# A change to a kernel

A Trainium2 kernel in raw Bass. Each change is traced through the code before it is run; then its result is given, and at the end why.

## The inputs

From the reference program:

~~~python
D_MODEL = 1024
BATCH = 1
SEQ = 2048
DEPTH = 1
DEC_BATCH = 8
DEC_SEQ = 4
PAST_LEN = 2048
PAGE_SIZE = 128
W_GROUP = D_MODEL // 4
D_MIX = 4 * W_GROUP
N_HEADS = 4
HEAD_DIM = W_GROUP // N_HEADS
N_IN_COLS = 9 * W_GROUP
CONV_A = 4
CONV_B = 3
RGLRU_C = 8.0
POOL_WINDOWS = (2, 4, 8, 16)
POOL_BUF = max(POOL_WINDOWS) - 1
POOL_GROUP = W_GROUP // len(POOL_WINDOWS)
D_FF = 4 * D_MODEL
Q_BLOCK = 128
SB_BIAS_INIT = -7.0
ALPHA = (2.0 * DEPTH) ** 0.25
BETA = (8.0 * DEPTH) ** -0.25
LN_EPS = 1e-5
kernel_name = "hybrid_parallel_heads_decode_step"
~~~

The reference program's inputs, by name, type and shape:

~~~text
x_prompt: float32 [1, 2048, 1024]
x_sample: float32 [8, 4, 1024]
cache_k: float32 [1, 160, 128, 4, 64]
cache_v: float32 [1, 160, 128, 4, 64]
state_rglru_h: float32 [1, 8, 256]
state_conv_a: float32 [1, 8, 3, 256]
state_conv_b: float32 [1, 8, 2, 256]
state_pool: float32 [1, 8, 15, 256]
page_table: int32 [8, 16]
ln_in_g: float32 [1024]
ln_in_b: float32 [1024]
w_in: float32 [1, 1024, 2304]
conv_a_w: float32 [1, 4, 256]
conv_a_b: float32 [1, 256]
lru_wa: float32 [1, 4, 64, 64]
lru_ba: float32 [1, 256]
lru_wx: float32 [1, 4, 64, 64]
lru_bx: float32 [1, 256]
lru_lambda: float32 [1, 256]
conv_b_w: float32 [1, 3, 256]
sb_bias: float32 [1, 4]
pool_w: float32 [1, 4, 64, 64]
pool_scale: float32 [1, 256]
w_out: float32 [1, 1024, 1024]
ln1_g: float32 [1, 1024]
ln1_b: float32 [1, 1024]
w_ff1: float32 [1, 1024, 4096]
w_ff2: float32 [1, 4096, 1024]
ln2_g: float32 [1, 1024]
ln2_b: float32 [1, 1024]
~~~

## The kernel

This version passes the check below. Parts that the changes do not touch are left out, as marked.

~~~python
from contextlib import ExitStack, contextmanager
import numpy as np
import concourse.bass as bass
from concourse import mybir
F32 = mybir.dt.float32
F32R = mybir.dt.float32r
I32 = mybir.dt.int32
ACT = mybir.ActivationFunctionType
ALU = mybir.AluOpType
P = 128
D = 1024
KT = D // P
# ... lines 13 to 16 left out
BLK = 416
NB = TOK // BLK
ROW = 104
NR = BLK // ROW
NC_IN = 18
# ... lines 22 to 50 left out
XA, GA, XB, GB, GC, Q, K, V, XP = range(9)
ORDER = [(g, c) for g in (XA, GA, XB, GC, GB, XP, K, V, Q) for c in (0, 1)]
AT = {gc: n for n, gc in enumerate(ORDER)}
K0 = AT[K, 0]
# ... lines 55 to 61 left out
    a = SEQ + halo
    return tile[:, a:a + DECB * (halo + DECT)].rearrange("p (b t) -> p b t", b=DECB)
def new_of(tile):
    return tile[:, SEQ:TOK].rearrange("p (b t) -> p b t", b=DECB)
def ext_at(tile, halo):
    a = LASTW + halo
    return tile[:, a:a + DECB * (halo + DECT)].rearrange("p (b t) -> p b t", b=DECB)
def tile_of(t, k):
    return t[:, bass.ds(k, 1), :].rearrange("p o t -> p (o t)")
# ... lines 71 to 81 stand in the diff
    if r < 56:
        return "up", b, 3, r - 48
    if b < NB - 1 and r < 64:
        return "out", b + 1, 0, r - 56
    return "down", b, 3, r % 8
def tile_at(n):
# ... lines 88 to 93 stand in the diff
    p = 2 * i + q % 2
    if q < 2:
# ... lines 96 to 102 stand in the diff
FIRST = [SETS.index((c, h, c)) for c in range(CH) for h in range(NH)]
FINAL = [SETS.index((c, h, 0)) for c in range(CH) for h in range(NH)]
ALONE = 20
SLOTS = N_UNITS + 4
SHARE = (50, 50, SLOTS - ALONE - 100)
SLOT_AT = {}
for _b, _n in enumerate(SHARE):
    for _j in range(_n):
        SLOT_AT[base_of(_b) + 8 + _j] = ALONE + sum(SHARE[:_b]) + _j
ROWS2 = (1, 2, 4, 6)
KORD = (0, 1, 2, 3, 6, 7, 4, 5)
NEED = (4, 8, 12, 16, 16)
GRP = 4
# ... lines 116 to 136 stand in the diff
LASTW = SEQ - (NB - 1) * BLK
SUNITS = 2 * 4 * DECB
K_AT, V_AT = 10, 33
# ... lines 140 to 150 stand in the diff
def v_made(h, a):
    return 2 * a + h // 2
def v_tiles_done(tau):
    return len(V_AT_STEP) + len([t for t in V_AT_SLOT if t < tau])
TOPS = [t for t in range(N_UNITS) if SETS[t // 4][0] == SETS[t // 4][2]]
def unit(t):
    v, i = divmod(t, 4)
    c, h, a = SETS[v]
    return v, i, CHW if a < c else (i + 1) * P, a == c
def build(nc, x_all, w_all, pvec, lnp, rows2, gates_a, gates_x, poolw, sbh, sbr, masks, ident_d, ck, cv, ptab,
          st_h, st_a, st_b, st_p, y_out, kv_out, so_out):
    ctx = ExitStack()
    with ctx:
        def sb(name, shape, dt=F32, stack=ctx):
            return stack.enter_context(nc.sbuf_tensor(name, shape, dt))
        def sem(name):
            return ctx.enter_context(nc.semaphore(name))
        proj_d = nc.dram_tensor("proj_scratch", (NC_IN, P, TOK), F32, kind="Internal").ap()
        x1_d = nc.dram_tensor("x1_scratch", (KT, P, TOK), F32, kind="Internal").ap()
        vt_d = nc.dram_tensor("v_scratch", (CH, 2, P, 2, 4 * P), F32, kind="Internal").ap()
        y_d = nc.dram_tensor("mixed_scratch", (KT, P, TOK), F32, kind="Internal").ap()
        PS = ctx.enter_context(nc.psum_tensor("PS", [P, 8, 512], F32))
        ident = sb("ident", [P, P])
# ... lines 174 to 185 left out
        std = sb("std", [P, 4])
# ... lines 187 to 192 left out
        with ExitStack() as e1:
            xlate = sb("x_late", [P, NB - 2, 2, KT, BLK], F32R, e1)
            stage = sb("stage", [P, STG, BLK], F32, e1)
# ... lines 196 to 227 left out
        def x_hi(b):
            return xearly[:, b, 0, :, :] if b < 2 else xlate[:, b - 2, 0, :, :]
        def x_lo(b):
            return xearly[:, b, 1, :, :] if b < 2 else xlate[:, b - 2, 1, :, :]
# ... lines 232 to 236 left out
        def wp_hi(p):
            if p >= NC_IN:
                return w_hi(p - NC_IN)
            return wh[:, p_slot(p), :] if p_slot(p) < 2 else whp[p_slot(p) - 2][:, :]
        def wp_lo(p):
            if p >= NC_IN:
                return w_lo(p - NC_IN)
            return wl[:, p_slot(p), :] if p_slot(p) < 2 else wlp[p_slot(p) - 2][:, :]
        with ExitStack() as e:
            ah = sb("a_hi", [P, KT, BLK], F32R, e)
            al = sb("a_lo", [P, KT, BLK], F32R, e)
            xr = sb("x_residual", [P, KT, BLK], F32, e)
# ... lines 249 to 251 left out
            hf = sb("h_full", [P, 2, BLK], F32, e)
# ... lines 253 to 304 left out
        s_root = sem("root_tried")
# ... lines 306 to 308 left out
        s_pst, s_ev1 = sem("proj_step_done"), sem("proj_evacuated")
# ... lines 310 to 341 left out
        s_ylow, s_yc, s_yc_st = sem("y_low_made"), sem("y_head_made"), sem("y_head_stored")
        s_yin, s_yin2, s_x1in = sem("y_in"), sem("y_attention_in"), sem("x1_in")
        s_afree = sem("a_pair_used")
        s_yh, s_yl = sem("y_hi_made"), sem("y_lo_made")
        s_step, s_oev, s_ft = sem("step_done"), sem("outproj_evacuated"), sem("forward_transposed")
        s_r, s_hf, s_hh, s_hl = sem("relu_made"), sem("h_full_made"), sem("h_hi_made"), sem("h_lo_made")
        s_fev = sem("mlp_evacuated")
        s_xfa, s_xfd = sem("x_full_even_made"), sem("x_full_odd_made")
        s_row, s_out, s_so = sem("row_scaled"), sem("y_stored"), sem("state_stored")
# ... lines 351 to 356 stand in the diff
                for n in (2, 3):
                    eng.wait_ge(s_t1st[n], 16 * (NB - 1))
            if b == NB - 1 and i >= 2:
                eng.wait_ge(s_t1st[i - 2], 16 * NB)
                eng.wait_ge(other, b * KT + k - 3)
            elif b:
                eng.wait_ge(s_t1st[i], 16 * b)
                eng.wait_ge(other, (b - 1) * KT + k + 1)
        def wait_apart(eng, sem, value):
            eng.wait_ge(sem, value)
            eng.nop(nofuse=True)
# ... lines 368 to 399 left out
        def _(sp):
# ... lines 401 to 404 left out
            def load_raw(p):
                if p >= 2:
                    sp.wait_ge(s_wl, p - 1)
                sp.dma_start(raw[:, p % 2, :], w_all[AT[PORD[p]] if p < NC_IN else p]).then_inc(s_raw[p % 2], 16)
# ... lines 409 to 418 left out
            def store_stage(j):
                p, b = P_STEPS[j]
                g, c = PORD[p]
                dst = kv_out[2 * (g == V) + c] if g in (K, V) else proj_d[AT[g, c]]
                sp.wait_ge(s_ev1, j + 1)
                sp.dma_start(dst[:, b * BLK:(b + 1) * BLK], stage[:, j % STG, :]).then_inc(s_stg[j % STG], 16)
            load_rows(0)
            const(ident[:, :], ident_d)
# ... lines 427 to 464 left out
            def load_weights(n):
                sp.wait_ge(s_wl, n + (NC_IN - 1))
                sp.dma_start(raw[:, n % 2, :], w_all[tile_at(n)]).then_inc(s_raw[n % 2], 16)
            def stored(g, half, c):
                if c < 2:
                    for d in range(c * CHW // BLK, (c * CHW + CHW - 1) // BLK + 1):
                        j = P_AT[P_OF[g, half], d]
                        sp.wait_ge(s_stg[j % STG], 16 * (j // STG + 1))
            def load_q(w):
                c, h = divmod(w, NH)
                stored(Q, h // 2, c)
                rows = proj_d[AT[Q, h // 2], HD * (h % 2):HD * (h % 2) + HD, c * CHW:(c + 1) * CHW]
# ... lines 477 to 480 left out
            def load_k(v):
                c, h, a = SETS[v]
                stored(K, h // 2, a)
                rows = kv_out[h // 2, HD * (h % 2):HD * (h % 2) + HD, a * CHW:(a + 1) * CHW]
                if v:
                    sp.wait_ge(s_klo, v)
                for half in range(2):
                    sp.dma_start(kst[HD * half:HD * half + HD, :], rows).then_inc(s_kin2, 16)
            def load_v_rows(m):
                a, pair = divmod(m, 2)
# ... lines 491 to 496 stand in the diff
                sp.wait_ge(s_vlo, m + 1)
                tile = vmk[:, :, :, :].rearrange("p h j c -> p (h j c)").bitcast(F32)
                sp.dma_start(vt_d[m // 2, m % 2].rearrange("p h c -> p (h c)"), tile).then_inc(s_vts, 16)
            def load_v(v):
                c, h, a = SETS[v]
                sp.wait_ge(s_vts, 16 * (v_made(h, a) + 1))
                if v:
                    sp.wait_ge(s_av, v)
                sp.dma_start(vhl[:, :, :].rearrange("p j c -> p (j c)").bitcast(F32), vt_d[a, h // 2, :, h % 2]).then_inc(s_vin3, 16)
            def attention(tau):
# ... lines 507 to 516 left out
                if tau % 4 == 3 and (tau - 7) // 4 in FINAL:
                    w = FINAL.index((tau - 7) // 4)
                    c, h = divmod(w, NH)
# ... lines 520 to 523 left out
            def load_x1(b):
                if b:
                    sp.wait_ge(s_fev, (b - 1) * FT + KT)
                sp.dma_start(xr[:, :, :], x1_d[:, :, cols(b)].rearrange("k p t -> p k t")).then_inc(s_x1in, 16)
# ... lines 528 to 545 left out
            def sample_inputs():
                sp.wait_ge(s_yc_st, 16 * CH * NH)
                sp.wait_ge(s_pt, 16)
                for c in range(2):
                    for n, src in enumerate((proj_d[AT[Q, c]], kv_out[c], kv_out[2 + c])):
                        sp.dma_start(kqs[:, 2 * n + c, :], src[:, SEQ:TOK]).then_inc(s_kqs, 16)
            def sample_pages(u):
                if u == 0:
                    sp.wait_ge(s_bt, NB * KT + 4 * KT)
# ... lines 555 to 561 stand in the diff
                    for tau in p_taus(j, half):
                        if tau:
                            attention(tau)
                if j in V_AT_STEP:
                    store_v_tile(V_AT_STEP[j])
                store_stage(j)
                if j + 2 in V_AT_STEP:
# ... lines 569 to 575 stand in the diff
                    load_k(0)
                    load_y(0)
                if j == FIN_AT + 15:
                    load_x1(0)
            for u in range(STG):
                sp.wait_ge(s_stg[u], STORES[u])
            for m in s_t1st:
                sp.wait_ge(m, 16 * NB)
            sp.wait_ge(s_so, 16)
            load_y_attention(0)
# ... lines 586 to 592 stand in the diff
                            sample_pages(u)
# ... lines 594 to 604 stand in the diff
                if b < NB - 1:
                    if r == (20 if b < 3 else 28):
                        load_x1(b + 1)
                    if r == (40 if b < 3 else 50):
                        load_y(b + 1)
                    if r == 52:
                        load_y_attention(b + 1)
                if b == 3:
# ... lines 613 to 625 left out
        def _(pe):
            def turn_back(b, k):
# ... lines 628 to 632 left out
                for j in range(NR):
                    ins = pe.transpose(PS[:, 4 + k % 4, j * ROW:(j + 1) * ROW], x_rows(b)[0:ROW, j, k * P:(k + 1) * P],
                                       ident[0:ROW, 0:ROW])
                ins.then_inc(s_bt, 1)
            def project(j, amid=(), turned=()):
                p, b = P_STEPS[j]
                pe.wait_ge(s_wl, p + 1)
                if j >= 3:
                    pe.wait_ge(s_ev1, j - 2)
                out = PS[:, j % 3, 0:BLK]
                for k in range(KT):
# ... lines 644 to 651 left out
                    pe.matmul(out, w_h, x_hi(b)[:, k, :], start=(k == 0), stop=False)
                    pe.matmul(out, w_h, x_lo(b)[:, k, :], start=False, stop=False)
                    ins = pe.matmul(out, w_l, x_hi(b)[:, k, :], start=False, stop=(k == KT - 1))
                ins.then_inc(s_pst, 1)
# ... lines 656 to 690 left out
            def turn(t):
# ... lines 692 to 695 left out
                for j in range(w // P):
                    ins = pe.transpose(PS[:, 5 + 2 * (t % 2), j * P:(j + 1) * P], sP[:, t % 3, j * P:(j + 1) * P], ident[:, :])
                ins.then_inc(s_tr, 1)
            def turn_v(m):
# ... lines 700 to 702 left out
                for j in range(4):
                    ins = pe.transpose(PS[:, 4, j * P:(j + 1) * P], vmk[:, 0, j, :].bitcast(F32), ident[:, :])
# ... lines 705 to 731 left out
            def sample_new():
                pe.wait_ge(s_kqs, 96)
                for hp in range(2):
                    ins = pe.transpose(PS[0:SMP, 4, hp * P:(hp + 1) * P], kqs[:, 4 + hp, :], ident[:, :])
# ... lines 736 to 738 left out
                pe.wait_ge(s_yc, CH * NH)
# ... lines 740 to 746 left out
            def sample_turn(u):
# ... lines 748 to 752 left out
                for hp in range(2):
                    for g in range(4):
                        ins = pe.transpose(PS[:, 4 + 2 * (u % 2) + hp, g * P:(g + 1) * P],
                                           pg[:, u % RING, g * 2 * P + hp * P:g * 2 * P + (hp + 1) * P], ident[:, :])
# ... lines 757 to 767 left out
            def sample_w_turn(k):
# ... lines 769 to 773 left out
                if k == 0:
                    pe.transpose(PS[0:SMP, 5, 0:P], sS[:, PAST:PAST + SMP], ident[:, :])
                for j in range(4):
                    t = 4 * (3 - k) + j
                    ins = pe.transpose(PS[:, 4 + 2 * (k % 2), j * P:(j + 1) * P], sS[:, t * P:(t + 1) * P], ident[:, :])
                ins.then_inc(s_wsT, 1)
            def sample_values(m):
                b, c = divmod(m, 4)
# ... lines 782 to 814 left out
                    sample_w_turn(r - (K_AT + 19))
                m = 2 * (r - 1 - V_AT) + half
                if 0 <= m < 32:
                    sample_values(m)
                if half == 1 and r - V_AT >= 3 and (r - V_AT - 3) % 2 == 0 and (r - V_AT - 3) // 2 < DECB:
                    sample_pairs((r - V_AT - 3) // 2)
            def free_bank(n):
                kind, b, q, i = step_at(n)
                if kind == "up":
# ... lines 824 to 829 stand in the diff
                kind, b, q, i = step_at(n)
                if 0 in groups:
# ... lines 832 to 844 stand in the diff
                        elif kind == "up" and q == 0:
                            pe.wait_ge(s_xl, (NB + b) * KT + k + 1)
                        elif kind == "out" and g % 2 == 0:
                            pe.wait_ge(s_yl, b * 4 + g // 2 + 1)
                    w_h, w_l = w_hi(n)[:, k * P:(k + 1) * P], w_lo(n)[:, k * P:(k + 1) * P]
                    pe.matmul(out, w_h, mh_[:, k, :], start=(g == 0), stop=False)
                    pe.matmul(out, w_h, ml_[:, k, :], start=False, stop=False)
                    ins = pe.matmul(out, w_l, mh_[:, k, :], start=False, stop=(g == KT - 1))
                    if kind == "up" and q == 3 and i == KT - 1 and b < NB - 1 and g in (1, 3, 5):
                        ins.then_inc(s_afree, 1)
                if KT - 1 in groups:
                    ins.then_inc(s_step, 1)
            def forward(src, e, j, lnb):
                for k in range(KT):
                    bank = 4 + 2 * (j % 2) + k // 4
                    ins = pe.transpose(PS[0:ROW, bank, (k % 4) * P:(k % 4 + 1) * P], src[:, k, j * ROW:(j + 1) * ROW], ident[:, :])
                ins.then_inc(s_ft, 1)
            def first_half(src):
                for j in range(NR):
                    for k in range(4):
                        ins = pe.transpose(PS[0:ROW, 4 + j, k * P:(k + 1) * P], src[:, k, j * ROW:(j + 1) * ROW], ident[:, :])
                    ins.then_inc(s_fh, 1)
            def second_half(src, done):
                for j in range(NR):
                    pe.wait_ge(s_fc, done + j + 1)
                    for k in range(4):
                        ins = pe.transpose(PS[0:ROW, 4 + j, k * P:(k + 1) * P], src[:, 4 + k, j * ROW:(j + 1) * ROW], ident[:, :])
                    ins.then_inc(s_ft, 1)
            def norm1_row(b, j):
                if j == 0:
                    pe.wait_ge(s_oev, (b + 1) * KT)
# ... lines 876 to 879 left out
                forward(xr, 0, j, 0)
            def norm1_back(b, ks):
                for k in ks:
                    if b == 0 and k < 4:
                        pe.wait_ge(s_natd, NR)
                        pe.wait_ge(s_nat, NATB + k + 1)
                    if b and k == 0:
                        pe.wait_ge(s_nat, NATB + b * NR + NR)
                    if k >= 4:
                        pe.wait_ge(s_xfd if k % 2 else s_xfa, XFB + b * 4 + (k - 4) // 2 + 1)
                    for j in range(NR):
                        ins = pe.transpose(PS[:, 4 + k % 4, j * ROW:(j + 1) * ROW], nat3[0:ROW, j, k * P:(k + 1) * P],
                                           ident[0:ROW, 0:ROW])
                    ins.then_inc(s_bt, 1)
            def norm2_row(b, j):
                if j == 0:
                    pe.wait_ge(s_fev, (b + 1) * FT)
                if j >= 2:
                    pe.wait_ge(s_row, b * NR + j - 1)
                forward(acc, 0, j, 0)
            pe.wait_ge(s_const, CONST_ALL)
            for j in range(NB * GRP, N_P):
                if j - 1 in A_AT:
# ... lines 903 to 909 stand in the diff
                    turn_v(V_AT_STEP[j])
# ... lines 911 to 927 stand in the diff
                if b >= 0:
                    if b < NB - 1 and r in (65, 67):
                        if r == 65 and b < len(SHARE):
                            attention_paused(ALONE + sum(SHARE[:b + 1]))
                        norm1_row(b + 1, r - 65)
                        norm1_row(b + 1, r - 64)
                    if b < NB - 1 and r in (69, 70, 71):
                        norm1_back(b + 1, (2 * r - 138, 2 * r - 137))
                    if b >= 1 and r == 0:
                        norm1_back(b, (6, 7))
# ... lines 938 to 949 left out
                elif n > 1:
                    dense(n)
            pe.wait_ge(s_fev, NB * FT)
            second_half(acc, NR)
        @block.scalar
        def _(act):
            own = Tally(act, s_act)
            def split_hi(p):
# ... lines 958 to 964 stand in the diff
                act.activation(dst, src, ACT.Identity, bias=nmr[0:ROW, col:col + 1], scale=rstd[0:ROW, col:col + 1]).then_inc(s_nat, 1)
            def block_std(b):
                act.wait_ge(s_ve, b + 1)
                act.activation(std[0:ROW, :], var[0:ROW, :], ACT.Sqrt).then_inc(s_std, 1)
            def block_norm(b):
                act.wait_ge(s_nmr, b + 1)
                for j in (0, 2):
                    row = x_rows(b)[0:ROW, j, :]
                    act.activation(row, row, ACT.Identity, bias=nmr[0:ROW, j:j + 1], scale=rstd[0:ROW, j:j + 1]).then_inc(s_nat, 2)
            def block_back(b, ks):
                for k in ks:
# ... lines 976 to 983 left out
                    act.activation(x_hi(b)[:, k, :], x_full(b, k), ACT.Copy).then_inc(s_xh, 1)
            def put_out(j):
                act.wait_ge(s_pst, j + 1)
                if j >= STG:
                    act.wait_ge(s_stg[j % STG], 16 * (j // STG))
                act.activation(stage[:, j % STG, :], PS[:, j % 3, 0:BLK], ACT.Copy).then_inc(s_ev1, 1)
            act.wait_ge(s_mzero, 1)
            act.activation(std[0:ROW, :], gsel[0:ROW, 0, 0, 0:NR], ACT.Sqrt).then_inc(s_root, 1)
            wait_apart(act, s_root, 1)
# ... lines 993 to 1017 left out
            def a_act(n):
                c, b = divmod(n, NB)
# ... lines 1020 to 1028 left out
                act.activation(aq[:, :], ar[:, :], ACT.Sqrt)
                act.wait_ge(s_ain[n % 2], A_IN[n])
                act.activation(ag[:, n % 2, :], ag[:, n % 2, :], ACT.Gelu_apprx_tanh).then_inc(s_aact, 1)
            def d_act(n):
# ... lines 1033 to 1035 left out
                act.activation(d6[:, :], PS[:, 5, 0:BLK], ACT.Copy, bias=0.0, scale=pv[:, n // NB, PSC:PSC + 1]).then_inc(s_dev, 1)
            def round_q(w):
# ... lines 1038 to 1040 left out
                act.activation(qs[:, w % 2, :], qst[:, :], ACT.Copy).then_inc(s_qhi, 1)
            def round_k(v):
                act.wait_ge(s_kin2, 32 * (v + 1))
                if v >= 2:
                    act.wait_ge(s_z, 4 * (v - 1))
                act.activation(khl[:, v % 2, 0, :], kst[:, :], ACT.Copy).then_inc(s_khi, 1)
            def round_v(m):
                act.wait_ge(s_vtr, m + 1)
                act.activation(vmk[:, :, :, 0:HD], PS[:, 4, :].rearrange("p (j h d) -> p h j d", h=2, d=HD), ACT.Copy).then_inc(s_vhi, 1)
            def sigmoids(t):
# ... lines 1051 to 1056 stand in the diff
                if t >= 5:
                    act.wait_ge(s_w, t - 4)
                    act.wait_ge(s_car, t)
                act.activation(nP[:, t % 5, 0:w], PS[:, 6, 0:w], ACT.Sigmoid, scale=-HD ** -0.5, bias=nbias_h[:, h:h + 1]).then_inc(s_sn, 1)
            def round_w(t):
                v, i, w, top = unit(t)
                act.wait_ge(s_tr, t + 1)
                if i == 0 and v:
                    act.wait_ge(s_av, v)
                nj = w // P
                act.activation(wth[:, 0:nj, i * P:(i + 1) * P], PS[:, 5 + 2 * (t % 2), 0:w].rearrange("p (j q) -> p j q", q=P),
                               ACT.Copy).then_inc(s_wth, 1)
            def low_part(w):
# ... lines 1070 to 1072 left out
                act.activation(ytm[:, :], PS[HD:P, 3, :], ACT.Copy).then_inc(s_ylow, 1)
# ... lines 1074 to 1086 left out
            def hi_ahead(n):
                if n >= N_STEPS:
                    return
                if n >= 3:
                    act.wait_ge(s_step, n - 2)
                act.wait_ge(s_raw[n % 2], 16 * (NC_IN // 2 + 1 + n // 2))
                act.activation(w_hi(n), raw[:, n % 2, :], ACT.Copy).then_inc(s_wh, 1)
            def hidden(n):
                kind, b, q, i = step_at(n)
                f = b * FT + q * KT + i
# ... lines 1097 to 1107 stand in the diff
                if b:
                    if g < 3:
                        act.wait_ge(s_afree, (b - 1) * 3 + g + 1)
                    else:
                        act.wait_ge(s_step, base_of(b - 1) + 56)
                act.activation(ah[:, k:k + 2, :], yin[:, k:k + 2, :], ACT.Copy).then_inc(s_yh, 1)
            def row_std(e):
                j = e % NR
                act.wait_ge(s_ve, NB + e + 1)
                act.activation(std[0:ROW, j:j + 1], var[0:ROW, j:j + 1], ACT.Sqrt).then_inc(s_std, 1)
# ... lines 1118 to 1124 left out
            def half_copies(done):
                for j in range(NR):
                    act.wait_ge(s_fh, done + j + 1)
                    act.activation(nat3[0:ROW, j, 0:512], PS[0:ROW, 4 + j, :], ACT.Copy).then_inc(s_fc, 1)
            def half_norms(e, n1):
                act.wait_ge(s_ve, NB + e + NR)
                act.activation(std[0:ROW, :], var[0:ROW, :], ACT.Sqrt).then_inc(s_std, NR)
# ... lines 1132 to 1140 left out
            def norm1_back(b, ks):
                for k in ks:
                    if k % 2 == 0:
                        act.wait_ge(s_bt, (NB + b) * KT + k + 1)
                        act.activation(xr[:, k, :], PS[:, 4 + k % 4, 0:BLK], ACT.Identity, bias=ln_gb[:, 3, k:k + 1],
                                       scale=ln_gb[:, 2, k:k + 1]).then_inc(s_xfa, 1)
                        wait_apart(act, s_xfa, XFB + b * 4 + k // 2 + 1)
                    else:
                        act.wait_ge(s_xfd, XFB + b * 4 + k // 2 + 1)
                    act.activation(ah[:, k, :], xr[:, k, :], ACT.Copy).then_inc(s_xh, 1)
            def norm2_std(b, j):
                row_std(NR * min(2 * b + 2, 2 * NB - 1) + j)
            def z_low(e):
# ... lines 1154 to 1162 left out
                act.activation(zlow[HD * half:HD * half + HD, 0:w], PS[HD - HD * half:P - HD * half, 3, at_:at_ + w], ACT.Copy).then_inc(s_zlow, 1)
# ... lines 1164 to 1169 left out
            def pages_hi(u):
# ... lines 1171 to 1178 left out
                act.activation(ghl[:, u % 2, 0, :], src, ACT.Copy).then_inc(s_ghi, 1)
            def sample_w_hi(k):
                act.wait_ge(s_wsT, k + 1)
                if k == 0:
                    act.activation(wnw[:, :, 0:16], PS[0:SMP, 5, 0:P].rearrange("p (b r) -> p b r", r=16), ACT.Copy)
                t = 4 * (3 - k)
                act.activation(wsp[:, t:t + 4, :, 0:16], PS[:, 4 + 2 * (k % 2), :].rearrange("p (j b r) -> p j b r", b=DECB, r=16),
                               ACT.Copy).then_inc(s_wsh, 1)
            def sample_rows(b):
# ... lines 1188 to 1190 left out
                act.activation(yrow[:, b % 2, :], PS[0:32, 3 + 3 * (b % 2), 0:2 * P], ACT.Copy).then_inc(s_yrow, 1)
            def sample(r):
                if r == K_AT - 1:
                    act.wait_ge(s_vnt, 1)
                    act.activation(vnw[:, 0, :], PS[0:SMP, 4, 0:2 * P], ACT.Copy).then_inc(s_vnh, 1)
# ... lines 1196 to 1209 left out
                    if 0 <= m < 32:
                        pages_hi(32 + m)
                if r - V_AT >= 2 and (r - V_AT - 2) % 2 == 0 and (r - V_AT - 2) // 2 < DECB:
                    sample_rows((r - V_AT - 2) // 2)
            for j in range((NB - 1) * GRP, N_P):
                if j == NB * GRP:
                    act.wait_ge(s_const, CONST_ALL)
                    act.wait_ge(s_lam, 1)
                    own.up(act.activation(lam[:, :, 1], lam[:, :, 0], ACT.Exp, scale=-1.0))
# ... lines 1219 to 1225 stand in the diff
                    round_v(V_AT_STEP[j])
                for half in range(2):
                    for tau in p_taus(j, half):
                        attention(tau)
                put_out(j)
                if j in SPLIT:
                    split_hi(SPLIT[j])
                if j >= N_P - 3:
                    split_y(0, j - (N_P - 3))
                if j in A_AT:
                    a_act(A_AT[j])
                if j - 1 in D_AT:
                    d_act(D_AT[j - 1])
# ... lines 1239 to 1262 stand in the diff
                if b >= 0 and n < N_STEPS:
                    if b < NB - 1 and r == 55:
                        for g in range(3):
                            split_y(b + 1, g)
                    if b < NB - 1 and r in (65, 67):
                        norm1_rows(b + 1, (r - 65, r - 64))
                    if b < NB - 1 and r in (69, 70, 71):
                        norm1_back(b + 1, (2 * r - 138, 2 * r - 137))
                    if b >= 1 and r == 0:
                        norm1_back(b, (6, 7))
# ... lines 1273 to 1276 left out
        def _(dve):
# ... lines 1278 to 1300 left out
            def block_nmr(b):
# ... lines 1302 to 1304 left out
                own.up(dve.reciprocal(rstd[0:ROW, :], std[0:ROW, :]))
# ... lines 1306 to 1312 left out
            def block_back(b, ks):
                for k in ks:
                    if k % 2:
# ... lines 1316 to 1319 left out
                        for d in (k - 1, k):
                            dve.wait_ge(s_xh, b * KT + d + 1)
                            dve.tensor_tensor(x_lo(b)[:, d, :], x_full(b, d), x_hi(b)[:, d, :].bitcast(F32), ALU.subtract).then_inc(s_xl, 1)
# ... lines 1323 to 1390 left out
            def a_conv(n):
                c, b = divmod(n, NB)
# ... lines 1393 to 1402 left out
            def a_rest(n):
                c, b = divmod(n, NB)
# ... lines 1405 to 1423 left out
            def b_mix(n):
                c, b = divmod(n, NB)
# ... lines 1426 to 1441 left out
            def d_mix(n):
                c, b = divmod(n, NB)
# ... lines 1444 to 1527 left out
                    round_v(V_AT_SLOT[tau])
                if tau % 4 == 3 and (tau - 7) // 4 in FINAL:
                    head(FINAL.index((tau - 7) // 4))
            def lo_ahead(n):
                if n >= N_STEPS:
                    return
                dve.wait_ge(s_wh, n + (NC_IN + 1))
                dve.tensor_tensor(w_lo(n), raw[:, n % 2, :], w_hi(n).bitcast(F32), ALU.subtract).then_inc(s_wl, 1)
# ... lines 1536 to 1542 stand in the diff
                    dve.scalar_tensor_tensor(out=xr[:, o, :], in0=xr[:, o, :], scalar=ALPHA, in1=ps, op0=ALU.mult,
                                             op1=ALU.add).then_inc(s_oev, 1)
                elif q == 0:
                    if o == 0 and b:
                        dve.wait_ge(s_ft, NR * (2 * b + 1))
                    dve.scalar_tensor_tensor(out=acc[:, o, :], in0=xr[:, o, :], scalar=ALPHA, in1=ps, op0=ALU.mult,
                                             op1=ALU.add).then_inc(s_fev, 1)
                else:
                    dve.tensor_tensor(acc[:, o, :], acc[:, o, :], ps, ALU.add).then_inc(s_fev, 1)
            def hidden_lo(n):
                kind, b, q, i = step_at(n)
                f = b * FT + q * KT + i
                dve.wait_ge(s_hh, f + 1)
                dve.tensor_tensor(hl[:, i, :], hf[:, f % 2, :], hh[:, i, :].bitcast(F32), ALU.subtract).then_inc(s_hl, 1)
# ... lines 1557 to 1569 left out
            def row_rstd(e):
                j = e % NR
                dve.wait_ge(s_std, NB + e + 1)
                op(dve.reciprocal(rstd[0:ROW, j:j + 1], std[0:ROW, j:j + 1]))
# ... lines 1574 to 1577 left out
            def half_rstd(e):
# ... lines 1579 to 1587 left out
                op(dve.reciprocal(rstd[0:ROW, :], std[0:ROW, :]))
# ... lines 1589 to 1623 left out
            def norm1_back(b, ks):
                for k in ks:
                    if k % 2:
                        dve.wait_ge(s_bt, (NB + b) * KT + k + 1)
                        dve.tensor_scalar(xr[:, k, :], PS[:, 4 + k % 4, 0:BLK], ln_gb[:, 2, k:k + 1], ln_gb[:, 3, k:k + 1],
                                          ALU.mult, ALU.add).then_inc(s_xfd, 1)
                for k in ks:
                    dve.wait_ge(s_xh, (NB + b) * KT + k + 1)
                    dve.tensor_tensor(al[:, k, :], xr[:, k, :], ah[:, k, :].bitcast(F32), ALU.subtract).then_inc(s_xl, 1)
# ... lines 1633 to 1644 left out
            def sample_new(part):
# ... lines 1646 to 1660 left out
                if part == 2:
# ... lines 1662 to 1666 left out
                    own.up(dve.tensor_tensor(sel[:, :], ident[0:32, 0:16], ident[0:32, 16:32], ALU.add))
# ... lines 1668 to 1733 left out
            for j in range(NB * GRP + 1, N_P):
                if j in A_AT:
                    a_conv(A_AT[j])
                if j - 3 in A_AT:
                    a_rest(A_AT[j - 3])
                if j in B_AT:
                    b_mix(B_AT[j])
                if j in D_AT:
                    d_mix(D_AT[j])
                if j == FIN_AT:
                    own.sync()
# ... lines 1745 to 1751 stand in the diff
                    round_v(V_AT_STEP[j])
                for half in range(2):
                    for tau in p_taus(j, half):
                        if tau:
                            scan(tau - 1)
                        attention(tau)
                if j >= N_P - 3:
                    split_y(0, j - (N_P - 3))
            lo_ahead(2)
# ... lines 1761 to 1770 stand in the diff
                if n and step_at(n - 1)[0] == "up":
                    hidden_lo(n - 1)
                if b == 3:
                    sample(r)
                if n:
# ... lines 1776 to 1787 stand in the diff
                    if b < NB - 1 and r == 55:
                        for g in range(3):
                            split_y(b + 1, g)
                    if b < NB - 1 and r in (65, 67):
                        norm1_rows(b + 1, (r - 65, r - 64))
                    if b < NB - 1 and r in (69, 70, 71):
                        norm1_back(b + 1, (2 * r - 138, 2 * r - 137))
                    if b >= 1 and r == 0:
                        norm1_back(b, (6, 7))
# ... lines 1797 to 1800 left out
        def _(pool):
# ... lines 1802 to 1808 left out
            pool.wait_ge(s_pst, NB * GRP)
# ... lines 1810 to 1813 left out
            def stored(g, c, b):
                for d in range(max(0, b - 1), b + 1):
                    j = P_AT[P_OF[g, c], d]
# ... lines 1817 to 1819 left out
            def with_halo(dst, g, c, b, halo, sem):
                n0 = LASTW if b == NB - 1 else BLK
                pool.dma_start(dst[:, 0 if b else halo:halo + n0], proj_d[AT[g, c], :, span(b, halo)]).then_inc(sem, 16)
            def a_load(n):
                c, b = divmod(n, NB)
# ... lines 1825 to 1830 left out
                pool.dma_start(ag[:, n % 2, :], proj_d[AT[GA, c], :, b * BLK:(b + 1) * BLK]).then_inc(s_ain[n % 2], 16)
                if b == NB - 1:
                    pool.dma_start(ext_at(x, BUFA)[:, :, BUFA:], new_of(proj_d[AT[XA, c]])).then_inc(s_ain[n % 2], 16)
                    pool.dma_start(ext_at(x, BUFA)[:, :, 0:BUFA], st_a[c]).then_inc(s_ain[n % 2], 16)
            def b_load(n):
                c, b = divmod(n, NB)
# ... lines 1837 to 1839 left out
                for g, dst in ((XB, bx), (GC, bc)):
                    stored(g, c, b)
                    pool.dma_start(dst[:, 0 if b else BUFB:BUFB + BLK], proj_d[AT[g, c], :, lo:(b + 1) * BLK]).then_inc(s_bin, 16)
                stored(GB, c, b)
                pool.dma_start(bg[:, :], proj_d[AT[GB, c], :, b * BLK:(b + 1) * BLK]).then_inc(s_bin, 16)
                if b == NB - 1:
                    pool.dma_start(ext_at(bu, BUFB)[:, :, 0:BUFB], st_b[c]).then_inc(s_bin, 16)
            def d_load(n):
                c, b = divmod(n, NB)
# ... lines 1849 to 1853 left out
                if b == NB - 1:
                    pool.dma_start(ext_at(x, BUFP)[:, :, BUFP:], new_of(proj_d[AT[XP, c]])).then_inc(s_din[n % 2], 16)
                    pool.dma_start(ext_at(x, BUFP)[:, :, 0:BUFP], st_p[c]).then_inc(s_din[n % 2], 16)
            def put(row, n, src, made, which):
                c, b = divmod(n, NB)
                pool.wait_ge(made, n + 1)
                pool.dma_start(y_d[row + c, :, b * BLK:(b + 1) * BLK], src).then_inc(s_mst[which], 16)
            for j in range(NB * GRP, N_P):
# ... lines 1862 to 1908 left out
def kernel(**inputs):
# ... lines 1910 to 1912 left out
    w_in = _tiles(f["w_in"][0], 1, NC_IN)[[2 * g + c for g, c in ORDER]]
# ... lines 1914 to 1943 left out
    outs = {"y_out": (TOK, D), "kv_out": (4, P, TOK), "so_out": (P, 2, SO_N)}
    nc = bacc.Bacc("TRN2", target_bir_lowering=False, num_devices=1)
    args = [nc.dram_tensor(k, a.shape, mybir.dt.from_np(a.dtype), kind="ExternalInput").ap() for k, a in arrays.items()]
    args += [nc.dram_tensor(k, s, F32, kind="ExternalOutput").ap() for k, s in outs.items()]
    build(nc, *args)
    got = run_bass_kernel_spmd(nc, [arrays], core_ids=[0]).results[0]
    y, kv, so = got["y_out"], got["kv_out"], got["so_out"]
# ... lines 1951 to 1965 left out
~~~

## The check

Each version is built for the chip and then run in the instruction-level simulator with its race detector on. The run must end, and the outputs must be finite and agree with the reference within bounds. A version can fail by a data race, a semaphore race, a deadlock, NaN or inf, wrong values, a read of memory that it has not written, or a refusal by the build. The simulator fills memory that was never written with NaN and refuses most reads of bytes that still belong to an earlier tile.

## Change 1, to the kernel above

~~~diff
--- before.py
+++ after.py
@@ -71,11 +71,13 @@
 def rev(ap):
     return ap[:, ::-1]
 def base_of(b):
-    return KT + STEPS_B * b
+    return PRE + STEPS_B * b
 def step_at(n):
     if n < KT:
         return "out", 0, 0, n
-    b, r = divmod(n - KT, STEPS_B)
+    if n < PRE:
+        return "late", 0, 0, n - KT
+    b, r = divmod(n - PRE, STEPS_B)
     if r < 48:
         q, i = divmod(r, 16)
         return ("up", b, q, i) if i < KT else ("down", b, q, i - KT)
@@ -88,6 +90,8 @@
     kind, b, q, i = step_at(n)
     if kind == "out":
         return NC_IN + i
+    if kind == "late":
+        return AT[V, i]
     if kind == "up":
         f = KT * q + i
         return f + (26 if f < 8 else 26 if f < 16 else 42)
@@ -96,7 +100,8 @@
         return 42 + p
     return p + (74 if p < 4 else 82)
 STEPS_B = FT + FT + KT
-N_STEPS = KT + NB * STEPS_B - KT
+PRE = KT + 2
+N_STEPS = PRE + NB * STEPS_B - KT
 CH = SEQ // CHW
 SETS = [(c, h, a) for c in range(CH) for h in range(NH) for a in range(c, -1, -1)]
 N_SETS, N_UNITS = len(SETS), 4 * len(SETS)
@@ -116,21 +121,21 @@
 FIN = NC_IN - GRP
 P_STEPS = [(p, b) for b in range(NB) for p in range(GRP)]
 P_STEPS += [(p, b) for p in range(GRP, FIN) for b in range(NB)]
-P_STEPS += [(p, b) for b in range(NB) for p in range(FIN, NC_IN)]
+P_STEPS += [(p, b) for b in range(NB) for p in range(FIN, NC_IN) if b < NB - 1 or p < NC_IN - 2]
 N_P = len(P_STEPS)
 P_AT = {pb: j for j, pb in enumerate(P_STEPS)}
 FIN_AT = P_AT[FIN, 0]
 STG = 4
 STORES = [16 * len(range(u, N_P, STG)) for u in range(STG)]
 PORD = [(XA, 0), (GA, 0), (XA, 1), (GA, 1), (XB, 0), (GC, 0), (GB, 0), (XP, 0), (XB, 1), (GC, 1), (GB, 1), (XP, 1)] + [
-    (g, c) for g in (K, V, Q) for c in (0, 1)]
+    (g, c) for g in (K, Q, V) for c in (0, 1)]
 P_OF = {gc: p for p, gc in enumerate(PORD)}
 A_AT = {21 + 3 * n: n for n in range(2 * NB)}
 B_AT = {j: n for n, j in enumerate((37, 40, 43, 46, 49, 55, 57, 59, 61, 63))}
 D_AT = {j: n for n, j in enumerate((50, 52, 54, 56, 58, 60, 62, 64, 66, 68))}
-SPLIT = {16: 4, 17: 5, 24: 6, 29: 7, 34: 8, 39: 9, 44: 10, 49: 11, 54: 12, 59: 13, 60: 14, 62: 15, 64: 16, 69: 17, 86: 18, 88: 19}
-SLOT_OF = {14: 2, 15: 3, 16: 0, 17: 1, 18: 2, 19: 0}
-FREED = {4: 0, 5: 1, 14: 2, 15: 3, 16: 12, 17: 13, 18: 14, 19: 16}
+SPLIT = {16: 4, 17: 5, 24: 6, 29: 7, 34: 8, 39: 9, 44: 10, 49: 11, 54: 12, 59: 13, 64: 14, 66: 15, 67: 16, 69: 17, 84: 18, 86: 19}
+SLOT_OF = {14: 0, 15: 3, 16: 2, 17: 1, 18: 2, 19: 0}
+FREED = {4: 0, 5: 1, 14: 12, 15: 3, 16: 2, 17: 13, 18: 16, 19: 14}
 A_IN = [16 * (2 * (n // 2 + 1) + 2 * len([m for m in range(n % 2, n + 1, 2) if m % NB == NB - 1])) for n in range(2 * NB)]
 B_IN = [16 * (3 * (n + 1) + (n + 1) // NB) for n in range(2 * NB)]
 D_IN = [16 * (n // 2 + 1 + 2 * len([m for m in range(n % 2, n + 1, 2) if m % NB == NB - 1])) for n in range(2 * NB)]
@@ -140,11 +145,11 @@
 def p_slot(p):
     return p if p < GRP else SLOT_OF.get(p, p % 2)
 def last_p_step(p):
-    return P_AT[p, NB - 1]
+    return P_AT[p, NB - 1] if (p, NB - 1) in P_AT else P_AT[p, NB - 2]
 def freed_by(p):
     return FREED.get(p, p - 2)
 def p_taus(j, half):
-    tau = 2 * (j - 80) + 1 + half
+    tau = 2 * (j - 78) + 1 + half
     return [tau] if 0 <= tau < ALONE else []
 V_AT_STEP = {78: 0, 81: 1, 83: 2}
 V_AT_SLOT = {24: 3, 40: 4, 60: 5, 80: 6, 110: 7}
@@ -351,6 +356,7 @@
         s_fh, s_fc, s_natd = sem("first_half_transposed"), sem("first_half_copied"), sem("first_half_normalised")
         s_gain, s_row2 = sem("second_half_gained"), sem("second_half_scaled")
         s_gb = sem("gb_in")
+        s_lev, s_late = sem("late_evacuated"), sem("late_stored")
         def place_free(eng, other, b, k):
             i = k // 2
             if b == NB - 1 and k < 2:
@@ -491,6 +497,8 @@
                 stored(V, pair, a)
                 if m:
                     sp.wait_ge(s_vts, 16 * m)
+                if a == CH - 1:
+                    sp.wait_ge(s_late, 32)
                 rows = vmk[:, 0, :, :].rearrange("p j c -> p (j c)").bitcast(F32)
                 sp.dma_start(rows, kv_out[2 + pair, :, a * CHW:(a + 1) * CHW]).then_inc(s_vin2, 16)
             def store_v_tile(m):
@@ -555,7 +563,7 @@
                     sp.wait_ge(s_out, 16 * NR * 3)
                 page_loads(sp, u)
             for j in range((NB - 1) * GRP, N_P):
-                if j == FIN_AT + 9:
+                if j == FIN_AT + 7:
                     load_q(1)
                     load_k(1)
                 for half in range(2):
@@ -569,7 +577,7 @@
                     load_v_rows(V_AT_STEP[j + 2])
                 if j in SPLIT:
                     load_raw(SPLIT[j] + 2)
-                if j == FIN_AT + 7:
+                if j == FIN_AT + 5:
                     for m in s_mst:
                         sp.wait_ge(m, 16 * 2 * NB)
                     load_q(0)
@@ -586,7 +594,7 @@
             sp.dma_start(ptb[:, :], ptab).then_inc(s_pt, 16)
             sp.dma_start(gb2[:, :, :], rows2).then_inc(s_gb, 16)
             for n in range(N_STEPS):
-                b, r = divmod(n - KT, STEPS_B)
+                b, r = divmod(n - PRE, STEPS_B)
                 if b == 3:
                     if r == 9:
                         for u in range(0, RING, 2):
@@ -594,11 +602,15 @@
                     for u in range(RING, SUNITS, 2):
                         if r == (K_AT + (u - RING) // 2 if u < 32 + RING else V_AT + (u - 36) // 2):
                             sample_pages(u)
+                if n - KT in (2, 3):
+                    i = n - KT - 2
+                    sp.wait_ge(s_lev, i + 1)
+                    sp.dma_start(kv_out[2 + i, :, (NB - 1) * BLK:], stage[:, i, :]).then_inc(s_late, 16)
                 if n + 4 < N_STEPS:
                     load_weights(n + 4)
                 if n in SLOT_AT:
                     attention(SLOT_AT[n])
-                if n < KT:
+                if n < PRE:
                     continue
                 if b >= 1 and r - 1 in ROWS2:
                     store_row(b - 1, ROWS2.index(r - 1))
@@ -824,6 +836,8 @@
                     pe.wait_ge(s_r, b * FT + q * KT + i + 1)
                 elif kind == "down":
                     pe.wait_ge(s_fev, b * FT + q * KT + i + 1)
+                elif kind == "late":
+                    pe.wait_ge(s_lev, i + 1)
                 else:
                     pe.wait_ge(s_oev, b * KT + i + 1)
             def dense(n, groups=range(KT)):
@@ -832,13 +846,22 @@
                     pe.wait_ge(s_wl, n + (NC_IN + 1))
                     if n >= 3:
                         free_bank(n - 3)
+                    else:
+                        pe.wait_ge(s_ev1, N_P - 2 + n)
                 order = KORD if kind == "out" or (kind == "up" and q == 3 and i == KT - 1) else range(KT)
                 mh_, ml_ = (hh, hl) if kind == "down" else (ah, al)
-                out = PS[:, n % 3, 0:BLK]
+                if kind == "late":
+                    mh_, ml_ = x_hi(NB - 1), x_lo(NB - 1)
+                out = PS[:, (N_P + n) % 3, 0:BLK]
                 for g in groups:
                     k = order[g]
                     if b == 3 and n >= base_of(3) and g == 4:
                         sample(n - base_of(3), 1)
+                    if n == KT and g == 2:
+                        pe.wait_ge(s_oev, KT)
+                        second_half(xr, 0)
+                    if n == KT + 1 and g == 4:
+                        norm1_back(0, range(4))
                     if i == 0:
                         if kind == "down":
                             pe.wait_ge(s_hl, b * FT + q * KT + k + 1)
@@ -903,7 +926,7 @@
                     a_gates(A_AT[j - 1])
                 if j - 2 in D_AT:
                     d_product(D_AT[j - 2])
-                if j == FIN_AT + 9:
+                if j == FIN_AT + 7:
                     pe.wait_ge(s_agev, 4 * NB)
                     pe.wait_ge(s_dev, 2 * NB)
                 if j in V_AT_STEP:
@@ -911,17 +934,14 @@
                 for tau in p_taus(j, 0):
                     attention(tau)
                 project(j, p_taus(j, 1))
-            pe.wait_ge(s_ev1, N_P)
             for n in range(N_STEPS):
-                b, r = divmod(n - KT, STEPS_B)
+                b, r = divmod(n - PRE, STEPS_B)
                 if n == KT - 3:
                     attention_paused(ALONE)
                     pe.wait_ge(s_oev, 4)
                     first_half(xr)
-                if n == KT:
-                    pe.wait_ge(s_oev, KT)
-                    second_half(xr, 0)
-                    norm1_back(0, range(KT))
+                if n == PRE:
+                    norm1_back(0, range(4, KT))
                 if n == N_STEPS - 3:
                     pe.wait_ge(s_fev, NB * FT - 4)
                     first_half(acc)
@@ -958,7 +978,7 @@
                 act.wait_ge(s_raw[p % 2], 16 * (p // 2 + 1))
                 if p >= 4:
                     act.wait_ge(s_pst, last_p_step(freed_by(p)) + 1)
-                if p == FIN:
+                if p == FIN + 1:
                     act.wait_ge(s_mst[0], 16 * 2 * NB)
                 act.activation(wp_hi(p), raw[:, p % 2, :], ACT.Copy).then_inc(s_wh, 1)
             def norm(src, dst, j, col):
@@ -1051,6 +1071,8 @@
                 v, i, w, top = unit(t)
                 c, h, a = SETS[v]
                 act.wait_ge(s_z, t + 1)
+                if t == 0:
+                    act.wait_ge(s_pst, P_AT[NC_IN - 1, 1] + 1)
                 if t >= 3:
                     act.wait_ge(s_tr, t - 2)
                 act.activation(sP[:, t % 3, 0:w], PS[:, 6, 0:w], ACT.Sigmoid, scale=HD ** -0.5, bias=bias_h[:, h:h + 1])
@@ -1097,11 +1119,16 @@
                 act.wait_ge(s_step, n + 1)
                 if f >= 2:
                     act.wait_ge(s_hl, f - 1)
-                act.activation(hf[:, f % 2, :], PS[:, n % 3, 0:BLK], ACT.Relu).then_inc(s_r, 1)
+                if f == 0:
+                    act.wait_ge(s_late, 32)
+                act.activation(hf[:, f % 2, :], PS[:, (N_P + n) % 3, 0:BLK], ACT.Relu).then_inc(s_r, 1)
                 wait_apart(act, s_r, f + 1)
                 act.activation(hf[:, f % 2, :], hf[:, f % 2, :], ACT.Square).then_inc(s_hf, 1)
                 wait_apart(act, s_hf, f + 1)
                 act.activation(hh[:, i, :], hf[:, f % 2, :], ACT.Copy).then_inc(s_hh, 1)
+            def late_out(i):
+                act.wait_ge(s_step, KT + i + 1)
+                act.activation(stage[:, i, :], PS[:, (N_P + KT + i) % 3, 0:BLK], ACT.Copy).then_inc(s_lev, 1)
             def split_y(b, g):
                 k = KORD[2 * g]
                 act.wait_ge(s_yin2 if k == 4 else s_yin, 16 * (b + 1) if k == 4 else 32 * (b + 1))
@@ -1219,7 +1246,7 @@
                     act.wait_ge(s_lam, 2)
                     own.up(act.activation(lam[:, :, 3], lam[:, :, 2], ACT.Ln))
                     act.wait_ge(s_lam, 3)
-                if j == FIN_AT + 9:
+                if j == FIN_AT + 7:
                     round_q(0)
                     round_k(0)
                 if j in V_AT_STEP:
@@ -1239,24 +1266,31 @@
             hi_ahead(2)
             split_y(0, 3)
             for n in range(N_STEPS + 1):
-                b, r = divmod(n - KT, STEPS_B)
+                b, r = divmod(n - PRE, STEPS_B)
                 if 0 <= b < NB - 1 and r == 56:
                     split_y(b + 1, 3)
                 if n and step_at(n - 1)[0] == "up":
                     hidden(n - 1)
+                if n and step_at(n - 1)[0] == "late":
+                    late_out(n - 1 - KT)
                 if b == 3:
                     sample(r)
                 if n:
                     hi_ahead(n + 2)
                 if n in SLOT_AT:
                     attention(SLOT_AT[n])
-                b, r = divmod(n - KT, STEPS_B)
+                b, r = divmod(n - PRE, STEPS_B)
                 if n == KT - 3:
                     act.wait_ge(s_yl, 4)
                     half_copies(0)
+                    act.activation(std[0:ROW, :], ident[0:ROW, 0:NR], ACT.Sqrt).then_inc(s_root, 1)
+                    wait_apart(act, s_root, 2)
                 if n == KT:
                     half_norms(0, 0)
-                    norm1_back(0, range(KT))
+                if n == KT + 1:
+                    norm1_back(0, range(4))
+                if n == PRE:
+                    norm1_back(0, range(4, KT))
                 if n == N_STEPS - 3:
                     act.wait_ge(s_out, 16 * NR * (NB - 1))
                     half_copies(NR)
@@ -1536,7 +1570,7 @@
             def result(n):
                 kind, b, q, o = step_at(n)
                 dve.wait_ge(s_step, n + 1)
-                ps = PS[:, n % 3, 0:BLK]
+                ps = PS[:, (N_P + n) % 3, 0:BLK]
                 if kind == "out":
                     if o == 0:
                         dve.wait_ge(s_x1in, 16 * (b + 1))
@@ -1745,7 +1779,7 @@
                     dve.sem_inc(s_sodone, 1)
                 if j - 1 in SPLIT:
                     split_lo(SPLIT[j - 1])
-                if j == FIN_AT + 9:
+                if j == FIN_AT + 7:
                     round_q(0)
                     round_k(0)
                 if j in V_AT_STEP:
@@ -1761,10 +1795,10 @@
             split_y(0, 3)
             for n in range(N_STEPS + 1):
                 tau = SLOT_AT.get(n, -1)
-                b, r = divmod(n - KT, STEPS_B)
+                b, r = divmod(n - PRE, STEPS_B)
                 if 0 <= b < NB - 1 and r == 56:
                     split_y(b + 1, 3)
-                if n and step_at(n - 1)[0] != "up":
+                if n and step_at(n - 1)[0] in ("out", "down"):
                     result(n - 1)
                 if 1 <= tau < N_UNITS + 1:
                     scan(tau - 1)
@@ -1776,12 +1810,17 @@
                     lo_ahead(n + 2)
                 if tau >= 0:
                     attention(tau)
-                b, r = divmod(n - KT, STEPS_B)
+                b, r = divmod(n - PRE, STEPS_B)
                 if n == KT - 3:
                     half_stats(0)
                 if n == KT:
                     norm1_halves()
-                    norm1_back(0, range(KT))
+                if n == KT + 1:
+                    norm1_back(0, (0, 1))
+                    norm1_back(0, (2, 3))
+                if n == PRE:
+                    norm1_back(0, (4, 5))
+                    norm1_back(0, (6, 7))
                 if n == N_STEPS - 3:
                     half_stats(NR)
                 if b >= 0 and n < N_STEPS:
~~~

### Trace

1. Hunks in order.
- `PRE = KT + 2`: dense steps 8 and 9 become "late". `base_of`, `step_at`, `tile_at` and `N_STEPS` shift by 2.
- `P_STEPS` drops (16,4) and (17,4). `PORD` becomes K, Q, V. `SPLIT`, `SLOT_OF`, `FREED`, `last_p_step` and `p_taus` change.
- New semaphores `s_lev` and `s_late`.
- SP: a late wait in `load_v_rows`, loads of q/k/y two steps earlier, two late stores from `stage` to `kv_out`.
- PE: banks `(N_P + n) % 3`, late operands `x_hi(4)`/`x_lo(4)`, norm transposes moved inside steps 8 and 9.
- ACT: the `s_mst[0]` wait moves to p=15, sigmoid wait at t=0, `late_out`, early Sqrt on `std`, `s_late` wait before `hf`.
- DVE: result bank, no result for "late", `norm1_back` in pairs.

2. Counts. NB=5, so N_P = 20+50+18 = 88 and FIN_AT = 70. Steps 70..85 are p 14..17 for blocks 0..3; 86 and 87 are p 14, 15 of block 4. `STORES` = 16·22 each. The last tau pair gives 19 at j=87, and tau 0 falls at j=77 half 1, matching `FIN_AT + 7`.

3. Does each weight slot come free before its rewrite? p14 goes to slot 0, held by p12 whose last step is 64; `SPLIT[64]` follows `put_out(64)`, which waits `s_pst` 65. p15 (slot 3) and p16 (slot 2) replace p3 and p2, whose last steps are 19 and 18. p17 (slot 1) follows p13, last step 69, split at 69. p18 follows p16, last step `P_AT[16, 3]` = 84, split at 84. p19 follows p14, last step 86, split at 86. The first write to a `whp` slot is now p15, where `if p == FIN + 1` waits for the mixers; p16 follows on the same engine.

4. Can raw loads lock up? Raw p16 is issued at SP j=64 and waits `s_wl` 15, made by DVE at 65. Raw p17 at 66 waits 16 (DVE 67), p18 at 67 waits 17 (DVE 68), p20 at 84 waits 19 (DVE 85), p21 at 86 waits 20 (DVE 87). None of those DVE splits needs a raw tile SP has not already issued.

5. Banks 0..2. Projections 85, 86, 87 use banks 1, 2, 0. Dense n=0,1,2 use (88+n)%3 = 1, 2, 0 and wait `s_ev1` 86, 87, 88, exactly those evacuations. n=8 waits `s_oev` 6. n=11 reuses step 8's bank and `free_bank(8)` waits `s_lev` 1; n=12 waits 2. `hidden`, `result` and `late_out` use the same formula.

6. Late weights: `tile_at(8)` = `AT[V, 0]`, `tile_at(9)` = `AT[V, 1]`. They are V's projection tiles and `w_all` starts in `ORDER`. The output is `kv_out[2 + i, :, 1664:]`, 416 columns, matching the omitted store.

7. Are stage slots 0 and 1 free when `late_out` writes them? Their last stores are j=84 and 85, and `late_out` waits only `s_step`. `put_out(87)` proves only slot 3's store 83. However, SP waits every `s_stg[u]` for `STORES[u]` before `load_y_attention(0)`. ACT runs `split_y(0, 3)` before the dense loop, with k = `KORD[6]` = 4, so it waits `s_yin2` 16. That chain orders the stores before the rewrite.

8. Do `hf`, `hh`, `ah` or `xr` overlay live late data? `ah`, `al` and `xr` are allocated under a second stack, after e1's `x_late` and `stage`. If e1 is closed first, three 13312-byte tiles cover x block 2 and block 3 high; block 4 starts 53248 bytes in. `load_x1(0)` at j=85 follows step 85, the last of block 3. `hf` is first written in `hidden(10)`, after `s_step` 11 and `s_late` 32. `hh` and `hl` follow it. Lines 249 to 251 are left out, so exact overlays cannot be listed; the `s_late` wait at f=0 fits `hf` lying on stage slots 0 and 1.

9. Readers of late V. Chunk 3 tiles m=6,7 are read for attention slots 80 and 110, with `sp.wait_ge(s_late, 32)`. Two DMAs give 32 in total, a full count as the Trainium skill's DMA page requires. SP issues the stores at n=10 and 11; the first attention slot is n=18, so SP cannot block on itself. `sample_inputs` comes later on SP.

10. Earlier attention. `load_q(0)` at j=75 needs `P_AT[14, 1]` = 74, already stored. V tile 0 is loaded at j=76 after `store_stage(76)`, needing `P_AT[16, 1]` = 76. Tile 1 at 79 needs 77; tile 2 at 81 needs 80. Could `load_v(0)` precede `store_v_tile(0)` at j=78? SP runs taus 1 and 2 first at j=78. The slot of `load_v` is left out; its `s_av` wait and heads at tau = 4v+7 suggest about 4v+3, so 3 at j=79.

11. `sigmoids(0)` runs at ACT j=77 before `put_out(77)`, where only `s_pst` 77 is known; the new wait asks 78. PE's `attention(0)` sits inside `project(77)` and the sigmoid of unit 0 is not needed to finish it, so `s_pst` reaches 78. `qst`, `kst` and `yin` loads at 75 follow the `s_mst` waits and block 0's end at step 73. Their addresses are left out.

12. Norm sequence. PE in step 8, before group 2, waits `s_oev` 8 from `result(7)`, which needs only `s_step` 8. `second_half` needs copies made at n=5. ACT's `half_norms` and DVE's `norm1_halves` at n=8 need `s_ft`, supplied mid-step. PE in step 9 before g=4 waits `s_natd` and `s_nat` from those. ACT at n=9 does `late_out(0)` on `s_step` 9, already given, then k 0..3. ACT k=1 needs DVE's `s_xfd` 1; DVE (0,1) then needs `s_xh` for 0 and 1; k=3 follows. No cycle. k 4..7 run at n=10 before `up` reads them.

13. `ah` rewrites at n=9 wait `s_bt`, issued by PE after all "out" steps; late matmuls read only x. Interleaved transposes use banks 4..7, while steps 8 and 9 accumulate in banks 0 and 1, so no `has_written` bit is cleared there (the skill's PSUM page: clearing is per bank).

14. The extra Sqrt writes `std[0:104, 0:4]` from `ident`, values 0 and 1, legal and finite. `s_root` goes to 2 with a wait before `half_norms` rewrites `std`. DVE's earlier reads are ordered through `s_nmr`.

15. Nothing printed breaks. The riskiest new access is `late_out` into `stage[:, 0:2]`, closed by the `s_stg` waits, then `s_yin2`. Residual risk lies in unseen overlays of x block 4 and in two-step-earlier attention buffers. The forecast is a pass.

Verdict before the run: it passes the check (chance of passing: 75 in 100).

### Result

The version passed the check. It also gave the right result on a Trainium2 chip.

## Why change 1 passed

A near version deadlocked:

~~~text
DeadlockException: Deadlock detected!
simulate(): machine quiescent with 20 timeline(s) still parked — deadlock:
  core 0 I-19999: parked on SemWait { wait: SyncWait { sync_type: semaphore, id: 235, ant_name: Some("late_stored"), wait_mode: sem_ge_imm, wait_value: Some(32), wait_reg: None }, receive_overhead_ns: 8 }
  core 0 I-25725: parked on SemWait { wait: SyncWait { sync_type: semaphore, id: 220, ant_name: Some("h_hi_made"), wait_mode: sem_ge_imm, wait_value: Some(1), wait_reg: None }, receive_overhead_ns: 7 }
[cut]
~~~

From that version to this one:

~~~diff
--- before.py
+++ after.py
@@ -603,12 +603,12 @@
                         if r == (K_AT + (u - RING) // 2 if u < 32 + RING else V_AT + (u - 36) // 2):
                             sample_pages(u)
+                if n - KT in (2, 3):
+                    i = n - KT - 2
+                    sp.wait_ge(s_lev, i + 1)
+                    sp.dma_start(kv_out[2 + i, :, (NB - 1) * BLK:], stage[:, i, :]).then_inc(s_late, 16)
                 if n + 4 < N_STEPS:
                     load_weights(n + 4)
                 if n in SLOT_AT:
                     attention(SLOT_AT[n])
-                if n - KT in (2, 3):
-                    i = n - KT - 2
-                    sp.wait_ge(s_lev, i + 1)
-                    sp.dma_start(kv_out[2 + i, :, (NB - 1) * BLK:], stage[:, i, :]).then_inc(s_late, 16)
                 if n < PRE:
                     continue
~~~

The tightest place is SP iteration n=11. ACT's `hidden(10)` is first in its iteration 11 and waits for `s_late` 32, which needs both stores. Only after it does ACT run `hi_ahead(13)`.

In the near version, SP at n=11 called `load_weights(15)` before the second store. That call waits for `s_wl` 15+17 = 32. Twenty of these come from the projection stage and `lo_ahead(2)` gives 21, so 32 is `lo_ahead(13)`. It needs `hi_ahead(13)`, which is behind `hidden(10)`. SP waits for the split, the split for ACT, and ACT for SP's store: a cycle.

The message fits: "late_stored" 32 is likely ACT in `hidden(10)`, and "h_hi_made" 1 is likely DVE in `hidden_lo(10)`, also ahead of `lo_ahead(13)`. The entry of SP itself is cut.

Here the block `if n - KT in (2, 3):` stands above `load_weights(n + 4)`. Before the second store SP needs only `load_weights(14)`, i.e. `s_wl` 31 from `lo_ahead(12)`, made in iteration 10, and `s_lev` 2 from `late_out(1)`, also iteration 10. The deciding rule, a wait blocks everything later on its engine's stream, comes from the code's order and the message.

The trace in hindsight. The forecast was right, but the place that decides it was not traced. Step 9 says "so SP cannot block on itself" from attention slot n=18 alone; it omits `load_weights(15)` and ACT's `s_late` wait ahead of `hi_ahead(13)`. Step 12's "No cycle" covers only the norm work.

False: step 3, "The first write to a `whp` slot is now p15"; p2 and p3 have slots 2 and 3 and write there earlier, so p15 is the first rewrite. Step 12, "`s_xfd` 1"; the code waits for `XFB + 1`, with `XFB` not printed.

The remaining slot, bank and store counts hold. Steps 8, 10 and 11 rested on left-out lines; the pass settles their doubts for the simulator, and the chip run gave right results.

To carry over. When a new store's completion gates another engine, list every wait ahead of that store in its issuer's stream, and check that none needs work which the gated engine does after its wait; here that meant following the weight prefetch through `s_wl` and `s_wh`.
